# A change to a kernel

A Trainium2 kernel in raw Bass. Each change is traced through the code before it is run; then its result is given, and at the end why.

## The inputs

From the reference program:

~~~python
D_MODEL = 1024
BATCH = 1
SEQ = 1024
DEPTH = 1
DEC_BATCH = 8
DEC_SEQ = 1
PAST_LEN = 2048
PAGE_SIZE = 128
HEAD_DIM = 64
ATTN_WIDTH = D_MODEL // 2
N_HEADS = ATTN_WIDTH // HEAD_DIM
N_KV_HEADS = 2
Q_PER_KV = N_HEADS // N_KV_HEADS
KV_WIDTH = N_KV_HEADS * HEAD_DIM
WINDOW = 128
ROPE_THETA = 10000.0
LRU_WIDTH = D_MODEL - ATTN_WIDTH
LRU_HEADS = 8
LRU_BLOCK = LRU_WIDTH // LRU_HEADS
CONV_WIDTH = 4
LRU_C = 8.0
IN_WIDTH = ATTN_WIDTH + 2 * KV_WIDTH + 2 * LRU_WIDTH
SPLITS = [ATTN_WIDTH, ATTN_WIDTH + KV_WIDTH, ATTN_WIDTH + 2 * KV_WIDTH, ATTN_WIDTH + 2 * KV_WIDTH + LRU_WIDTH]
N_GROUPS = 4
EXPERTS_PER_GROUP = 8
TOP_K = 2
D_EXPERT = D_MODEL // 4
EPS = 1e-6
NEG_INF = -1e30
kernel_name = "hymba_rglru_swa_sink_hmoe_step"
~~~

The reference program's inputs, by name, type and shape:

~~~text
x_prompt: float32 [1, 1024, 1024]
x_sample: float32 [8, 1, 1024]
cache_k_win: float32 [1, 8, 128, 2, 64]
cache_v_win: float32 [1, 8, 128, 2, 64]
state_conv: float32 [1, 8, 3, 512]
state_lru_h: float32 [1, 8, 512]
ln1_g: float32 [1, 1024]
w_in: float32 [1, 1024, 1792]
w_conv: float32 [1, 4, 512]
b_conv: float32 [1, 512]
w_rg_a: float32 [1, 8, 64, 64]
b_rg_a: float32 [1, 512]
w_rg_x: float32 [1, 8, 64, 64]
b_rg_x: float32 [1, 512]
lru_lambda: float32 [1, 512]
attn_sinks: float32 [1, 8]
gn_attn: float32 [1, 512]
gn_lru: float32 [1, 512]
w_out: float32 [1, 1024, 1024]
ln2_g: float32 [1, 1024]
w_router_grp: float32 [1, 1024, 4]
b_router_grp: float32 [1, 4]
w_router_exp: float32 [1, 1024, 32]
b_router_exp: float32 [1, 32]
w_exp_gate: float32 [1, 4, 8, 1024, 256]
w_exp_up: float32 [1, 4, 8, 1024, 256]
w_exp_down: float32 [1, 4, 8, 256, 1024]
final_g: float32 [1024]
~~~

## The kernel

This version passes the check below. Parts that the changes do not touch are left out, as marked.

~~~python
from contextlib import ExitStack
import numpy as np
import concourse.bass as bass
from concourse import mybir
F32 = mybir.dt.float32
BF16 = mybir.dt.bfloat16
I32 = mybir.dt.int32
U32 = mybir.dt.uint32
ALU = mybir.AluOpType
ACT = mybir.ActivationFunctionType
AX_X = mybir.AxisListType.X
ds = bass.ds
P = 128
D_MODEL = 1024
KD = D_MODEL // P
SEQ = 1024
NDEC = 8
TOKENS = SEQ + NDEC
NPT = SEQ // P
NT = NPT + 1
# ... lines 21 to 26 left out
ATTN = N_HEADS * HEAD_DIM
KV = N_KV * HEAD_DIM
# ... lines 29 to 38 left out
NE = N_GROUPS * N_PER_GROUP
NR = N_GROUPS + NE
D_EXPERT = D_MODEL // 4
KF = D_EXPERT // P
TOPK = 2
CAP = P
SLOTS = 96
STRIP = 32
PER_E = SLOTS // STRIP
PER_R = P // STRIP
# ... lines 49 to 54 stand in the diff
GUW = KD * 2 * D_EXPERT
F_G, F_D = (NE - NG) % NG, (NE - ND) % ND
DNW = KF * D_MODEL
# ... lines 58 to 61 left out
GELU_A = 0.044715
C_W, C_B, C_BA, C_BX, C_LAM, C_GN, C_ST, C_H0 = 0, 4, 5, 6, 7, 8, 9, 33
# ... lines 64 to 70 stand in the diff
    def up(self):
        self.n += 1
        return 1
    def now(self):
        return self.base + self.n
    def at(self, base):
        self.base, self.n = base, 0
def build(nc, a):
# ... lines 79 to 84 stand in the diff
            return ctx.enter_context(nc.sbuf_tensor(name, shape, dt))
        def sem(name):
            return ctx.enter_context(nc.semaphore(name))
        class Region:
            def __init__(self, t):
                self.t, self.words, self.at = t, t.shape[-1], 0
            def cut(self, *shape):
                n = int(np.prod(shape))
                v = self.t[:, self.at:self.at + n]
                self.at += n
                assert self.at <= self.words, (self.at, self.words)
                if len(shape) == 2:
                    v = v.rearrange("p (a b) -> p a b", a=shape[0])
                if len(shape) == 3:
                    v = v.rearrange("p (a b c) -> p a b c", a=shape[0], b=shape[1])
                return v
            def phase(self, at=0):
                self.at = at
        PS = ctx.enter_context(nc.psum_tensor("PS", [P, 8, 512], F32))
        cst = sb("cst", [P, K_N])
# ... lines 105 to 107 left out
        g1 = sb("g1", [P, KD])
        gna = sb("gna", [P, NFT])
        sinkb = sb("sinkb", [P, N_HEADS])
        sinkc = sb("sinkc", [N_HEADS, 1])
        chp = sb("chp", [P, NFT, C_N])
        drv = sb("drv", [P, NFT, 4])
# ... lines 114 to 120 stand in the diff
        comb = sb("comb", [P, NT, 2])
        xin = sb("xin", [P, 2, D_MODEL])
        rot = sb("rot", [P, 2, ATTN + KV])
        smo = sb("smo", [P, NFT, O_N])
        ident = cst[:, K_ID:K_ID + P]
        upper = cst[:, K_UP:K_UP + P]
# ... lines 127 to 132 left out
        RB = Region(big[:, n_e + n_c:])
# ... lines 134 to 145 left out
        wgu = [big[:, i * GUW:(i + 1) * GUW] for i in range(2)]
# ... lines 147 to 162 left out
        RD = Region(sb("RD", [P, 9240])[:, :])
# ... lines 164 to 214 left out
        lev = RD.cut(MAXV, NE)
        lex = RD.cut(MAXV, NE)
# ... lines 217 to 223 stand in the diff
        RD.phase()
        RB.phase()
        yp = RB.cut(4, TOPK * D_MODEL)
        RD.phase()
        ob = RD.cut(2, D_MODEL)
        RD.phase(RD.words - D_MODEL)
# ... lines 230 to 240 stand in the diff
        cst_in = sem("cst_in")
        par_in = sem("par_in")
# ... lines 243 to 266 left out
        en_ok = sem("en_ok")
        kT_ok = sem("kT_ok")
        attn_ok = sem("attn_ok")
        sqa_ok = sem("sqa_ok")
        asq_ok = sem("asq_ok")
        asum_ok = sem("asum_ok")
        drv_ok = sem("drv_ok")
        expl_ok = sem("expl_ok")
        diag_ok = sem("diag_ok")
        rbc_ps = sem("rbc_ps")
        rbc_ok = sem("rbc_ok")
# ... lines 278 to 310 left out
        kwin_out = sem("kwin_out")
# ... lines 312 to 316 left out
        var2_ok = sem("var2_ok")
        rs2_ok = sem("rs2_ok")
# ... lines 319 to 325 stand in the diff
        top_ok = sem("top_ok")
        eexp_ok = sem("eexp_ok")
        M_ok = sem("M_ok")
        rk_ps = sem("rk_ps")
        idx_ok = sem("idx_ok")
# ... lines 331 to 336 stand in the diff
        xgT_ps = sem("xgT_ps")
        xga_ok = sem("xga_ok")
        xgd_ok = sem("xgd_ok")
        gu_ps = sem("gu_ps")
# ... lines 341 to 348 left out
        pidg_ok = sem("pidg_ok")
# ... lines 350 to 354 left out
        ob_ok = sem("ob_ok")
        gm0 = sem("gm0")
# ... lines 357 to 363 stand in the diff
        wxy_in = [sem("wxy_in0"), sem("wxy_in1")]
        xt_out = [sem("xt_out0"), sem("xt_out1")]
        scat = [sem("scat0"), sem("scat1")]
        gu_in = [sem("gu_in%d" % i) for i in range(NG)]
        dn_in = [sem("dn_in%d" % i) for i in range(ND)]
        f_done = sem("f_done")
        xg_in = [sem("xg_in0"), sem("xg_in1"), sem("xg_in2")]
# ... lines 371 to 374 left out
        def unit(n):
            return n, n % 2, n % 3, n // 2, n // 3
        def further(v):
            return v + NU, 0, 0, v + NU // 2, v + NU // 3
        def expert(r, j):
            return (PER_R * r + j) // PER_E
# ... lines 381 to 389 left out
        def alone(eng):
            eng.sem_inc(passed, 1)
        @block.sync
        def _(sp):
            def load_x(t, p, rows, sems):
                sp.dma_start(xin[0:rows, p, :], a["x"][ds(t * P, rows), :]).then_inc(sems[p], 16)
            load_x(0, 0, P, x_in)
            sp.dma_start(cst[:, 0:K_MASK], a["cst"][:, 0:K_MASK]).then_inc(id_in, 16)
# ... lines 398 to 401 left out
            sp.dma_start(cst[:, K_MASK:], a["cst"][:, K_MASK:]).then_inc(cst_in, 16)
# ... lines 403 to 421 left out
            sp.dma_start(a["p_k"], rot[:, 1, ATTN:]).then_inc(kwin_out, 16)
            sp.dma_start(a["p_v"], v_all[:, NPT, :]).then_inc(kwin_out, 16)
            sp.dma_start(a["s_k"][:, WINDOW - 1, :], rot[0:NDEC, 0, ATTN:]).then_inc(kwin_out, 16)
            sp.dma_start(a["s_v"][:, WINDOW - 1, :], v_all[0:NDEC, NT, :]).then_inc(kwin_out, 16)
# ... lines 426 to 440 left out
            load_x(NPT, 0, NDEC, x_in2)
            load_x(TURN[1], 1, P, x_in2)
            sp.wait_ge(lru_ok, NFT + 1)
# ... lines 444 to 450 stand in the diff
            def load_dn(e):
                sp.dma_start(wdn[e % ND], a["wexp"][e, :, GUW:]).then_inc(dn_in[e % ND], 16)
            sp.wait_ge(sa_pv, NDEC)
            sp.wait_ge(vnew_out, 16)
            sp.wait_ge(kwin_out, 64)
# ... lines 456 to 458 left out
            for i in range(NT):
                t, p = TURN[i], i % 2
                rows = P if t < NPT else NDEC
# ... lines 462 to 465 left out
                sp.dma_start(xtab[t * P:t * P + rows, :], xn[0:rows, p, :]).then_inc(xt_out[p], 16)
            sp.wait_ge(op_ps, 2 * NT)
            load_dn(1)
            load_gu(2)
            load_dn(2)
            load_gu(3)
            sp.wait_ge(xg_in[0], 16)
            load_dn(3)
            load_dn(4)
            gone = 0
            for r in range(NU):
                for e in range(NE):
                    if e + NG < NE and last_round(e) == r:
                        sp.wait_ge(gu_ps, r + 1)
                        load_gu(e + NG)
# ... lines 481 to 486 left out
            sp.wait_ge(gu_ps, last_round(NE - NG) + 1)
# ... lines 488 to 491 left out
            with sp.If(nv > 0):
                with sp.Fori(0, nv) as v:
                    e = sp.value_load(vtab[0:1, ds(v, 1)], min_val=0, max_val=NE - 1)
                    sp.wait_ge(f_done, v + 1)
                    sp.dma_start(wgu[F_G], a["wexp"][ds(e, 1), :, 0:GUW].rearrange("o p n -> (o p) n")).then_inc(gu_in[F_G], 16)
                    sp.dma_start(wdn[F_D], a["wexp"][ds(e, 1), :, GUW:].rearrange("o p n -> (o p) n")).then_inc(dn_in[F_D], 16)
# ... lines 498 to 501 left out
            def load_y(t):
                rows = rows_of(t)
# ... lines 504 to 507 left out
            for t in range(NT):
# ... lines 509 to 512 left out
                rows = rows_of(t)
                sp.dma_start(a["y"][t * P:t * P + rows, :], ob[0:rows, t % 2, :]).then_inc(o_out[t % 2], 16)
            sp.wait_ge(o_out[0], 16 * 5)
            sp.wait_ge(o_out[1], 16 * 4)
            sp.wait_ge(kwin_out, 64)
# ... lines 518 to 521 left out
        def _(pool):
# ... lines 523 to 527 left out
            pool.memset(v_all[:, 0, :], 0.0).then_inc(mem0, 1)
            pool.memset(mT_all[:, 0:NFT, SEQ:], 0.0).then_inc(mem0, 1)
# ... lines 530 to 535 stand in the diff
            def sum_squares(b):
                pool.wait_ge(sqa_ok, b + 1)
                h = sqa[:, b % 2]
                nc.gpsimd.tensor_tensor(h[:, 0:2, :], h[:, 0:2, :], h[:, 2:4, :], ALU.add).then_inc(asum_ok, 1)
                pool.wait_ge(asum_ok, b + 1)
                nc.gpsimd.tensor_tensor(asq[:, b * P:(b + 1) * P], h[:, 0, :], h[:, 1, :], ALU.add).then_inc(asq_ok, 1)
            def rstd(t):
                pool.wait_ge(x_var, t + 1)
                root(rsx[:, t:t + 1], varx[:, t:t + 1], x_rstd)
# ... lines 545 to 551 left out
            pool.wait_ge(attn_ok, NPT)
# ... lines 553 to 573 left out
            def scatter(i):
                t, p = TURN[i], i % 2
                rows = P if t < NPT else NDEC
# ... lines 577 to 608 stand in the diff
                    pool.wait_ge(yo_out[p2], 16 * r2)
                nc.gpsimd.tensor_copy(pids[:, p2, :], lists[:, ds(col, 1), 1]).then_inc(pids_ok, 1)
# ... lines 611 to 613 left out
                alone(pool)
                pool.indirect_dma_start(ypair, bass.IndirectOffsetOnAxis(pids[:, p2, :].bitcast(U32), 0),
# ... lines 616 to 644 stand in the diff
                root(rs3[:, ds(t, 1)], ss3[:, ds(t, 1)], rs3_ok)
        @block.scalar
        def _(act):
            A = nc.scalar.activation
# ... lines 649 to 656 left out
            def softmax(b):
                act.wait_ge(nmax_ok, b + 1)
                A(es, dsink, ACT.Exp).then_inc(es_ok, 1)
                for h in range(N_HEADS):
                    e = E[:, h // 2, (h % 2) * 256:(h % 2 + 1) * 256]
                    A(e, e, ACT.Exp, bias=nm[:, h:h + 1], accum_out=rs[:, h:h + 1]).then_inc(exp_ok, 1)
            def evict_qkv(t):
# ... lines 664 to 667 left out
                if t < NPT:
                    A(u_sb[:, 0:ATTN], PS[:, 4, :], ACT.Copy, scale=rsx[:, t:t + 1])
                    A(u_sb[:, ATTN:], PS[:, 5, 0:KV], ACT.Copy, scale=rsx[:, t:t + 1]).then_inc(u_ok, 1)
                    A(v_all[:, t + 1, :], PS[:, 5, KV:2 * KV], ACT.Copy, scale=rsx[:, t:t + 1]).then_inc(v_ok, 1)
# ... lines 672 to 675 left out
                A(u_sb[0:NDEC, 3 * DQ:], PS[96:96 + NDEC, 4, 0:ATTN + KV - 3 * DQ], ACT.Copy, scale=r8).then_inc(u_ok, 1)
                A(v_all[0:NDEC, t + 1, :], PS[96:96 + NDEC, 4, ATTN + KV - 3 * DQ:DQ], ACT.Copy, scale=r8).then_inc(v_ok, 1)
            act.wait_ge(g1_in, 16)
            act.wait_ge(mem0, 7)
            def square_x(t):
# ... lines 681 to 683 left out
                A(junk[:, :], xin[:, t % 2, :], ACT.Square, accum_out=ssx[:, t:t + 1]).then_inc(x_sq, 1)
            def evict_q(t):
                act.wait_ge(qkT_ps, 2 * t + 1)
                A(qT.rearrange("q a c -> q (a c)"), PS[:, 7, :], ACT.Copy, scale=HEAD_DIM ** -0.5).then_inc(qT_ok, 1)
# ... lines 688 to 695 left out
            for t in range(1, NT):
# ... lines 697 to 703 left out
                for q in (0, 2, 3):
                    act.wait_ge(pt_ps, 2 * b + 1 + q // 2)
                    A(PT[:, q, :], PS[:, q, :], ACT.Copy).then_inc(pta_ok, 1)
# ... lines 707 to 710 left out
                A(sqa[:, b % 2].rearrange("q a c -> q (a c)"), PS[:, 6, :], ACT.Square).then_inc(sqa_ok, 1)
            act.wait_ge(par_in, 16 * 9)
            act.wait_ge(sa_s, 1 + 8 + 1)
            A(saS[0:8, :], saS[0:8, :], ACT.Exp)
            A(sa_es[0:8, :], sa_mx[0:8, :], ACT.Exp, bias=sinkc[:, :], scale=-1.0).then_inc(sa_e, 1)
            act.wait_ge(expl_ok, 1)
            A(drv[:, :, 0], drv[:, :, 0], ACT.Exp, scale=-1.0).then_inc(drv_ok, 1)
            act.wait_ge(sa_m, 2)
# ... lines 719 to 725 stand in the diff
                act.wait_ge(pool_done, 2 * f + 1)
                A(inn, yb, ACT.Square).then_inc(y2_ok, 1)
                for c in range(3):
# ... lines 729 to 732 left out
                    A(trs[:, cols], PS[:, 6, 0:CHUNK], ACT.Tanh, bias=dv[:, 0:1], scale=0.5).then_inc(gate_ok, 1)
                    act.wait_ge(gt_ps, 6 * f + 2 * c + 2)
                    A(tib[:, cols], PS[:, 7, 0:CHUNK], ACT.Tanh, bias=dv[:, 1:2], scale=0.5).then_inc(gate_ok, 1)
                act.wait_ge(gate_ok, 6 * f + 6 + 1)
                A(wv, trs, ACT.Exp, bias=dv[:, 3:4], scale=dv[:, 3:4]).then_inc(a_ok, 1)
                act.wait_ge(a_ok, f + 1)
                A(trs, trs, ACT.Tanh, bias=dv[:, 2:3], scale=dv[:, 2:3]).then_inc(s_ok, 1)
                act.wait_ge(inn_ok, f + 1)
                A(inn, inn, ACT.Tanh, scale=GELU_C).then_inc(th_ok, 1)
                act.wait_ge(s_ok, f + 2)
                A(sqh, trs, ACT.Sqrt, scale=0.25).then_inc(sqrt_ok, 1)
                act.wait_ge(out_ok, f + 1)
                A(sqb, yb, ACT.Square).then_inc(sqb_ok, 1)
# ... lines 746 to 757 left out
            for i in range(NT):
                t = TURN[i]
                rows = P if t < NPT else NDEC
                act.wait_ge(x2_ok, 2 * i + 2)
                act.wait_ge(ss2_ok, i + 1)
                A(junk[0:rows, :], x2_all[0:rows, t, :], ACT.Square, accum_out=ss2[0:rows, t:t + 1]).then_inc(ss2_ok, 1)
                if i >= 1:
                    act.wait_ge(r_ps, i)
                for half in range(2):
# ... lines 767 to 772 left out
                    A(xT2[:, 4 * half:4 * half + 4, 0:rows], src.rearrange("q (a c) -> q a c", a=4), ACT.Copy).then_inc(xT2a_ok, 1)
                act.wait_ge(lgx_ok, i + 1)
# ... lines 775 to 788 stand in the diff
                    act.wait_ge(yo_out[p2], 16 * r2)
                act.wait_ge(y_ps, 2 * n + 1)
                A(yo[:, p2, 0:512], PS[:, 5, :], ACT.Copy).then_inc(yoa_ok, 1)
            def unit_hT(u):
                n, p2, p3, r2, r3 = u
# ... lines 794 to 807 stand in the diff
            act.wait_ge(vtab_ok, 1)
            nv = act.value_load(vtab[0:1, 2 * MAXV:2 * MAXV + 1], min_val=0, max_val=MAXV)
            with act.If(nv > 0):
                with act.Fori(0, nv) as v:
                    unit_x(further(v))
# ... lines 813 to 816 left out
            with act.Fori(0, NT) as t:
                act.wait_ge(x3_ok, t + 1)
                act.wait_ge(ss3_ok, t + 1)
                A(junk[:, :], x2_all[:, ds(t, 1), :].rearrange("q o c -> q (o c)"), ACT.Square,
                  accum_out=ss3[:, ds(t, 1)]).then_inc(ss3_ok, 1)
        @block.vector
        def _(dve):
# ... lines 824 to 832 left out
            def variance(t):
                dve.wait_ge(x_sq, t + 1)
                V.tensor_scalar(varx[:, t:t + 1], ssx[:, t:t + 1], 1.0 / D_MODEL, EPS, ALU.mult, ALU.add).then_inc(x_var, 1)
# ... lines 836 to 894 left out
            dve.wait_ge(o_ps, NPT)
# ... lines 896 to 910 left out
            dve.wait_ge(asq_ok, NPT)
# ... lines 912 to 939 left out
            dve.wait_ge(drv_ok, 1)
# ... lines 941 to 980 left out
            with dve.Fori(0, NFT) as f:
# ... lines 982 to 986 left out
                V.tensor_copy(dv, drv[:, ds(f, 1), :].rearrange("q o c -> q (o c)")).then_inc(cp_ok, 1)
# ... lines 988 to 1057 left out
            for n in range(2):
                cols = slice(512 * n, 512 * n + 512)
                V.tensor_tensor(x2_all[0:NDEC, NPT, cols], decA[:, cols], decL[:, cols], ALU.add).then_inc(x2_ok, 1)
# ... lines 1061 to 1072 left out
            def variance2(i):
                t = TURN[i]
                dve.wait_ge(ss2_ok, i + 2)
                V.tensor_scalar(var2[:, t:t + 1], ss2[:, t:t + 1], 1.0 / D_MODEL, EPS, ALU.mult, ALU.add).then_inc(var2_ok, 1)
            def norm2(i):
                t, p = TURN[i], i % 2
                rows = P if t < NPT else NDEC
# ... lines 1080 to 1087 left out
            def choose(i):
# ... lines 1089 to 1105 left out
                V.tensor_scalar(ohg, cst[:, K_IE:K_IE + 4], sc[:, 4:5], None, ALU.is_equal).then_inc(dve_done, dq.up())
# ... lines 1107 to 1121 left out
                V.tensor_scalar(sc[:, 4:5], sc[:, 4:5], float(N_PER_GROUP), None, ALU.mult).then_inc(dve_done, dq.up())
# ... lines 1123 to 1125 left out
                V.tensor_scalar(rr[:, 3, :], rr[:, 0, :], float(CAP * MAXC - SLOTS), float(P * NU - SLOTS), ALU.mult, ALU.add).then_inc(dve_done, dq.up())
                for k in range(TOPK):
                    V.tensor_scalar(oh[:, k, :], cst[:, K_IE:K_IE + NE], rr[:, 0, k:k + 1], None, ALU.is_equal).then_inc(dve_done, dq.up())
# ... lines 1129 to 1131 left out
                V.tensor_scalar(M, M, cst[:, K_VALID + t:K_VALID + t + 1], None, ALU.mult).then_inc(M_ok, 1)
# ... lines 1133 to 1140 left out
                V.tensor_copy(comb[:, t, 0:1], sc[:, 7:8]).then_inc(dve_done, dq.up())
                V.tensor_tensor(comb[:, t, 1:2], sc[:, 7:8], sc[:, 3:4], ALU.mult).then_inc(dve_done, dq.up())
            def place(i, between=None):
# ... lines 1144 to 1150 left out
                V.tensor_tensor(jnk32, oh, rk.rearrange("q (o c) -> q o c", o=1).to_broadcast([P, TOPK, NE]), ALU.mult).then_inc(dve_done, dq.up())
# ... lines 1152 to 1154 left out
                V.scalar_tensor_tensor(rr[:, 2, :], rr[:, 1, :], float(SLOTS), rr[:, 3, :], ALU.is_ge, ALU.mult).then_inc(dve_done, dq.up())
                V.scalar_tensor_tensor(rr[:, 1, :], rr[:, 0, :], float(SLOTS), rr[:, 1, :], ALU.mult, ALU.add).then_inc(dve_done, dq.up())
                dve.wait_ge(dve_done, dq.now())
                V.tensor_tensor(vpos[:, 0, :], rr[:, 1, :], rr[:, 2, :], ALU.add).then_inc(dve_done, dq.up())
# ... lines 1159 to 1167 stand in the diff
            variance2(0)
            norm2(0)
# ... lines 1170 to 1201 left out
            V.tensor_tensor(lev, incl.rearrange("q (o c) -> q o c", o=1).to_broadcast([P, MAXV, NE]),
                                    bc(cst[:, K_IV:K_IV + MAXV], NE), ALU.is_le).then_inc(dve_done, dq.up())
# ... lines 1204 to 1209 left out
            V.tensor_tensor(ev[:, 1, :], cst[:, K_IV:K_IV + MAXV], ev[:, 1, :], ALU.subtract).then_inc(dve_done, dq.up())
            dve.wait_ge(dve_done, dq.now())
            V.scalar_tensor_tensor(ev[:, 1, :], ev[:, 0, :], float(MAXC), ev[:, 1, :], ALU.mult, ALU.add).then_inc(dve_done, dq.up())
            dve.wait_ge(dve_done, dq.now())
            V.tensor_scalar(ev[:, 1, :], ev[:, 1, :], float(NU), float(NCOL - 1), ALU.add, ALU.min).then_inc(dve_done, dq.up())
            V.tensor_scalar(ev[:, 0, :], ev[:, 0, :], float(NE - 1), None, ALU.min).then_inc(dve_done, dq.up())
# ... lines 1216 to 1222 left out
            V.memset(jnk32, 0.0).then_inc(cnt_ok, 1)
            def unit_h(u):
                n, p2, p3, r2, r3 = u
                dve.wait_ge(th2_ok, n + 1)
                V.scalar_tensor_tensor(hh[:, p2, :], hh[:, p2, :], 1.0, PS[:, 2 + p2, 0:D_EXPERT], ALU.add, ALU.mult)\
                    .then_inc(hg_ok, 1)
                dve.wait_ge(hg_ok, n + 1)
                V.scalar_tensor_tensor(hh[:, p2, :], hh[:, p2, :], 0.5, PS[:, 2 + p2, D_EXPERT:2 * D_EXPERT], ALU.mult,
# ... lines 1231 to 1251 stand in the diff
            with dve.If(nv > 0):
                with dve.Fori(0, nv) as v:
                    unit_x(further(v))
                    unit_h(further(v))
                    unit_y(further(v))
                dve.wait_ge(vtab_ok, 1)
# ... lines 1258 to 1265 stand in the diff
                if t >= 2:
                    dve.wait_ge(o_out[t % 2], 16 * (t // 2))
                V.scalar_tensor_tensor(ob[:, t % 2, :], x2_all[:, t, :], rs3[:, t:t + 1], gfb, ALU.mult, ALU.mult)\
                    .then_inc(ob_ok, 1)
            def mean(t):
                dve.wait_ge(ss3_ok, t + 2)
                V.tensor_scalar(ss3[:, t:t + 1], ss3[:, t:t + 1], 1.0 / D_MODEL, EPS, ALU.mult, ALU.add).then_inc(var3_ok, 1)
# ... lines 1273 to 1282 left out
        def _(pe):
            MM, TR = nc.tensor.matmul, nc.tensor.transpose
# ... lines 1285 to 1323 left out
            def turn_e(b):
                for lo in range(2):
                    for k in range(4):
                        h = 4 * lo + k
                        pe.wait_ge(en_ok, 8 * b + h + 1)
                        for kk in range(2):
                            at = (h % 2) * 256 + kk * P
# ... lines 1331 to 1345 left out
            def turn_qk(t):
# ... lines 1347 to 1353 left out
                TR(PS[:, 0, 0:P], rot[:, t % 2, ATTN:], ident).then_inc(qkT_ps, 1)
# ... lines 1355 to 1379 left out
            MM(PS[:, 2, 0:P], ones[:, :], dg[:, 1024:1024 + P], start=True, stop=True).then_inc(rbc_ps, 1)
            pe.wait_ge(rbc_ok, 1)
            pe.wait_ge(attn_ok, NPT)
            pe.wait_ge(sqa_ok, NPT)
# ... lines 1384 to 1452 left out
            def turn_x2(i, half):
# ... lines 1454 to 1459 left out
                for k in range(4 * half, 4 * half + 4):
                    at = slice((k % 4) * P, (k % 4 + 1) * P)
                    if t == NPT:
                        o = MM(PS[:, 7, 8 * k:8 * k + 8], x2_all[0:NDEC, t, k * P:(k + 1) * P], ident[0:8, 0:8],
                               start=True, stop=True)
                    else:
                        o = TR(PS[:, t_bank(i, half), at], x2_all[:, t, k * P:(k + 1) * P], ident)
                o.then_inc(xT2_ps, 1)
# ... lines 1468 to 1474 stand in the diff
                for k in range(KD):
                    if k % 4 == 0:
                        pe.wait_ge(xT2a_ok, 2 * i + k // 4 + 1)
                    o = MM(PS[0:rows, 4, 0:NR], xT2[:, k, 0:rows], wr[:, k, :], start=(k == 0), stop=(k == KD - 1))
                o.then_inc(r_ps, 1)
            def ranks(i):
# ... lines 1481 to 1484 left out
                MM(PS[:, 5, NE:2 * NE], ones[:, :], M, start=True, stop=True).then_inc(rk_ps, 1)
# ... lines 1486 to 1493 left out
            pe.wait_ge(asq_ok, NPT)
# ... lines 1495 to 1504 left out
            for t in range(NT):
                rows = P if t < NPT else NDEC
                at = slice(t * P, t * P + rows)
# ... lines 1508 to 1546 left out
            router(NT - 1)
            ranks(NT - 1)
# ... lines 1549 to 1573 stand in the diff
                n, p2, p3, r2, r3 = u
                for e in range(expert(n, 0), expert(n, PER_R - 1) + 1):
                    pe.wait_ge(dn_in[e % ND], 16 * (e // ND) + 16)
                pe.wait_ge(hTa_ok, n + 1)
                for half in range(2):
                    pe.wait_ge(yod_ok if half else yoa_ok, n + 1)
                    for k in range(KF):
                        at = k * D_MODEL + half * 512
                        for j in range(PER_R):
                            own = slice(STRIP * j, STRIP * j + STRIP)
                            o = MM(PS[own, 5 + half, :], hT[:, p2, k, own], wdn[expert(n, j) % ND][:, at:at + 512],
                                   start=(k == 0), stop=(k == KF - 1))
                    o.then_inc(y_ps, 1)
            def unit_gu(u):
                n, p2, p3, r2, r3 = u
# ... lines 1589 to 1598 stand in the diff
                n, p2, p3, r2, r3 = u
                pe.wait_ge(h_ok, n + 1)
                for k in range(KF):
                    o = TR(PS[:, 4, k * P:(k + 1) * P], hh[:, p2, k * P:(k + 1) * P], ident)
                o.then_inc(hT_ps, 1)
            def unit_y(u):
                n, p2, p3, r2, r3 = u
                pe.wait_ge(dn_in[F_D], 16 * (n - NU) + 16 * (len(range(F_D, NE, ND)) + 1))
                pe.wait_ge(hTa_ok, n + 1)
                for half in range(2):
                    pe.wait_ge(yod_ok if half else yoa_ok, n + 1)
                    for k in range(KF):
                        at = k * D_MODEL + half * 512
# ... lines 1612 to 1625 stand in the diff
            pe.wait_ge(vtab_ok, 1)
            nv = pe.value_load(vtab[0:1, 2 * MAXV:2 * MAXV + 1], min_val=0, max_val=MAXV)
            with pe.If(nv > 0):
                with pe.Fori(0, nv) as v:
                    unit_x(further(v))
# ... lines 1631 to 1633 left out
                    pe.wait_ge(y_ps, 2 * v + 2 * NU + 2)
                    pe.sem_inc(f_done, 1)
                pe.wait_ge(vtab_ok, 1)
def constants():
# ... lines 1638 to 1646 left out
    for t in range(NT):
        pos = t * P + np.arange(P) if t < NPT else np.full(P, PAST_LEN)
        ang = pos.astype(np.float32)[:, None] * inv.astype(np.float32)[None, :]
        c[:, K_CS + 64 * t:K_CS + 64 * t + 32] = np.cos(ang)
        c[:, K_CS + 64 * t + 32:K_CS + 64 * t + 64] = np.sin(ang)
    c[:, K_THR:K_THR + 8] = SLOTS + CAP * np.arange(8)
    c[:, K_IE:K_IE + NE] = np.arange(NE)
# ... lines 1654 to 1661 stand in the diff
    pair = [0, 4, 1, 5, 2, 6, 3, 7]
    cst, pay = constants()
    w_in = n["w_in"][0]
    q = w_in[:, :ATTN].reshape(D_MODEL, N_HEADS, HEAD_DIM)[:, pair].reshape(D_MODEL, ATTN)
    wqkv = np.concatenate([q, w_in[:, ATTN:QKV]], 1)
# ... lines 1667 to 1675 left out
    def chan(v):
        return v.reshape(NFT, P, -1).transpose(1, 0, 2)
    chp = np.concatenate([
        chan(n["w_conv"][0].T), chan(n["b_conv"][0]), chan(n["b_rg_a"][0]), chan(n["b_rg_x"][0]), chan(n["lru_lambda"][0]),
        chan(n["gn_lru"][0]), chan(n["state_conv"][0].transpose(2, 1, 0).reshape(LRU, 24)), chan(n["state_lru_h"][0].T)], 2)
# ... lines 1681 to 1687 stand in the diff
    out = {
        "x": np.concatenate([n["x_prompt"][0], n["x_sample"][:, 0]], 0),
        "cst": cst, "payload": pay, "g1": n["ln1_g"][0].reshape(KD, P).T, "g2c": n["ln2_g"][0].reshape(KD, P).T, "gna": gna,
        "sinkc": n["attn_sinks"][0][pair][:, None], "sinks": n["attn_sinks"][0], "chp": chp,
        "wr": tiles(np.concatenate([n["w_router_grp"][0], n["w_router_exp"][0]], 1)),
# ... lines 1693 to 1701 left out
def kernel(**inputs):
# ... lines 1703 to 1711 left out
    def rows(lo, hi):
# ... lines 1713 to 1720 left out
~~~

## The check

Each version is built for the chip and then run in the instruction-level simulator with its race detector on. The run must end, and the outputs must be finite and agree with the reference within bounds. A version can fail by a data race, a semaphore race, a deadlock, NaN or inf, wrong values, a read of memory that it has not written, or a refusal by the build. The simulator fills memory that was never written with NaN and refuses most reads of bytes that still belong to an earlier tile.

## Change 1, to the kernel above

~~~diff
--- before.py
+++ after.py
@@ -49,6 +49,9 @@
 NU = NE * SLOTS // P
 MAXC = -(-(TOKENS - SLOTS) // CAP)
 NCOL = NU + NE * MAXC
+NQ = P // STRIP
+CHUNK_D = D_MODEL // NQ
+NSTRIP = PER_R * NU
 MAXV = TOPK * TOKENS // (SLOTS + 1) + 1
 NG = 4
 ND = 5
@@ -64,7 +67,8 @@
 C_N = 41
 O_XS, O_HS, O_XL, O_HL, O_N = 0, 8, 16, 19, 20
 K_ID, K_UP, K_MASK, K_CS, K_THR, K_IE, K_IV, K_VALID = 0, 128, 256, 1280, 1856, 1864, 1896, 1920
-K_N = 1920 + NT
+K_Q = 1920 + NT
+K_N = K_Q + 1
 class Count:
     def __init__(self):
         self.base, self.n = 0, 0
@@ -79,6 +83,7 @@
     xtab = nc.dram_tensor("xtab", (TOKENS, D_MODEL), F32).ap()
     ypair = nc.dram_tensor("ypair", (TOPK * TOKENS, D_MODEL), F32).ap()
     rowlist = nc.dram_tensor("rowlist", (CAP * NCOL, 2), I32).ap()
+    toklist = nc.dram_tensor("toklist", (STRIP * PER_R * NCOL, 1), I32).ap()
     vnew = nc.dram_tensor("vnew", (NDEC, KV), F32).ap()
     with ExitStack() as ctx:
         def sb(name, shape, dt=F32):
@@ -114,7 +119,7 @@
         wr = sb("wr", [P, KD, NR])
         brb = sb("brb", [P, NR])
         g2c = sb("g2c", [P, KD])
-        payload = sb("payload", [P, NT, 4], I32)
+        payload = sb("payload", [P, NT, 5], I32)
         stat = sb("stat", [P, 12, NT])
         ssx, varx, rsx, val, ral, vll, rll, ss2, var2, rs2 = (stat[:, i, :] for i in range(10))
         ss3, rs3 = stat[:, 10, :], stat[:, 11, :]
@@ -217,7 +222,8 @@
         ev = RD.cut(2, MAXV)
         RD.phase()
         xg = RD.cut(3, D_MODEL)
-        xgT = RD.cut(2, KD, P)
+        xgT = RD.cut(2, D_MODEL)
+        xgU = xgT.rearrange("p b (k c) -> p b k c", k=KD)
         hh = RD.cut(2, D_EXPERT)
         hT = RD.cut(2, KF, P)
         yo = RD.cut(2, D_MODEL)
@@ -230,11 +236,14 @@
         gfb = RD.cut(D_MODEL)
         blank = gfb[:, D_MODEL - 2 * NCOL:].bitcast(I32).rearrange("p (n c) -> p n c", c=2)
         lists = rot[:, 0, 0:2 * NCOL].bitcast(I32).rearrange("p (n c) -> p n c", c=2)
+        tl = rot[:, 1, 0:NSTRIP].bitcast(I32)
+        pid = rot[:, 1, NSTRIP:2 * NSTRIP].bitcast(I32)
         junk = sb("junk", [P, D_MODEL], BF16)
         idxg = sb("idxg", [P, 8], U32)
         idxp = sb("idxp", [P, 8], U32)
         idxs = sb("idxs", [P, 2, 2], U32)
-        vpos = sb("vpos", [P, 3, 2], I32)
+        idxt = sb("idxt", [P, 2, 2], U32)
+        vpos = sb("vpos", [P, 5, 2], I32)
         pidg = sb("pidg", [P, 3, 1], I32)
         pids = sb("pids", [P, 2, 1], I32)
         vtab = sb("vtab", [1, 2 * MAXV + 2], I32)
@@ -319,7 +328,6 @@
         xn_ok = sem("xn_ok")
         xT2_ps = sem("xT2_ps")
         xT2a_ok = sem("xT2a_ok")
-        wr_ok = sem("wr_ok")
         r_ps = sem("r_ps")
         lgx_ok = sem("lgx_ok")
         ege_ok = sem("ege_ok")
@@ -331,6 +339,8 @@
         dec_ok = sem("dec_ok")
         lists_init = sem("lists_init")
         lists_in = sem("lists_in")
+        tscat = sem("tscat")
+        tl_in = sem("tl_in")
         cnt_ok = sem("cnt_ok")
         vtab_ok = sem("vtab_ok")
         passed = sem("passed")
@@ -357,7 +367,6 @@
         dve_done = sem("dve_done")
         pool_done = sem("pool_done")
         g_free = sem("g_free")
-        x3a = sem("x3a")
         gf_in = sem("gf_in")
         x_in = [sem("x_in0"), sem("x_in1")]
         x_in2 = [sem("x_in2_0"), sem("x_in2_1")]
@@ -444,7 +453,7 @@
             sp.dma_start(a["rec"], smo[:, :, :]).then_inc(smo_out, 16)
             sp.wait_ge(ss_ps, 2)
             sp.dma_start(g2b, a["g2"].partition_broadcast(P)).then_inc(pre_in, 16)
-            sp.wait_ge(lists_init, 16)
+            sp.wait_ge(lists_init, 32)
             sp.dma_start(gfb, a["gf"].partition_broadcast(P)).then_inc(gf_in, 16)
             def load_gu(e):
                 sp.dma_start(wgu[e % NG], a["wexp"][e, :, 0:GUW]).then_inc(gu_in[e % NG], 16)
@@ -530,6 +539,7 @@
             pool.memset(blank, NOROW).then_inc(gm0, 1)
             pool.wait_ge(gm0, 1)
             pool.dma_start(rowlist.rearrange("(p n) c -> p n c", p=CAP), blank).then_inc(lists_init, 16)
+            pool.dma_start(toklist.rearrange("(p n c) o -> p n (c o)", p=P, c=2), blank[:, 0:NCOL // 2, :]).then_inc(lists_init, 16)
             def root(out, var, signal):
                 nc.gpsimd.tensor_tensor(out, var, mhalf[:, 0:1], ALU.pow).then_inc(signal, 1)
             pool.wait_ge(mem0, 7)
@@ -577,32 +587,40 @@
                 pool.wait_ge(idx_ok, i + 1)
                 alone(pool)
                 for k in range(TOPK):
+                    pool.indirect_dma_start(toklist, bass.IndirectOffsetOnAxis(idxt[0:rows, p, k:k + 1], 0),
+                                            payload[0:rows, t, 4:5], None).then_inc(tscat, 16)
+                for k in range(TOPK):
                     pool.indirect_dma_start(rowlist, bass.IndirectOffsetOnAxis(idxs[0:rows, p, k:k + 1], 0),
                                             payload[0:rows, t, 2 * k:2 * k + 2], None).then_inc(scat[p], 16)
-            pool.wait_ge(lists_init, 16)
+            pool.wait_ge(lists_init, 32)
             root2(0)
             for i in range(1, NT):
                 root2(i)
                 scatter(i - 1)
             scatter(NT - 1)
-            pool.wait_ge(scat[0], 32 * 5)
-            pool.wait_ge(scat[1], 32 * 4)
-            pool.wait_ge(kwin_out, 64)
-            pool.dma_start(lists, rowlist.rearrange("(p n) c -> p n c", p=CAP)).then_inc(lists_in, 16)
             pool.wait_ge(r_ps, NT)
             for p in range(2):
                 pool.wait_ge(xt_out[p], 16 * (5 - p))
-            pool.wait_ge(lists_in, 16)
-            def gather(u, col):
-                n, p2, p3, r2, r3 = u
-                if not isinstance(n, int) or n >= 3:
-                    pool.wait_ge(xgT_ps, 2 * n - 4)
-                nc.gpsimd.tensor_copy(pidg[:, p3, :], lists[:, ds(col, 1), 0]).then_inc(pidg_ok, 1)
-                pool.wait_ge(pidg_ok, n + 1)
+            pool.wait_ge(tl_in, 16 * NQ)
+            nc.gpsimd.tensor_scalar(pid, tl, cst[:, K_Q:K_Q + 1], None, ALU.add).then_inc(gm0, 1)
+            pool.wait_ge(gm0, 2)
+            def gather(n):
+                p3 = n % 3
+                if n >= 3:
+                    pool.wait_ge(xgd_ok, n - 2)
                 alone(pool)
-                pool.indirect_dma_start(xg[:, p3, :], None, xtab,
-                                        bass.IndirectOffsetOnAxis(pidg[:, p3, :].bitcast(U32), 0),
-                                        bounds_check=TOKENS - 1, oob_is_err=False).then_inc(xg_in[p3], 16)
+                for j in range(PER_R):
+                    pool.indirect_dma_start(xg[:, p3, j * CHUNK_D:(j + 1) * CHUNK_D], None,
+                                            xtab.rearrange("t (q e) -> (t q) e", q=NQ),
+                                            bass.IndirectOffsetOnAxis(pid[:, PER_R * n + j:PER_R * n + j + 1].bitcast(U32), 0),
+                                            bounds_check=NQ * TOKENS - 1, oob_is_err=False).then_inc(xg_in[p3], 16)
+            def gather_rows(v, col):
+                nc.gpsimd.tensor_copy(pidg[:, 0, :], lists[:, ds(col, 1), 0]).then_inc(pidg_ok, 1)
+                pool.wait_ge(pidg_ok, v + 1)
+                alone(pool)
+                pool.indirect_dma_start(xg[:, 0, :], None, xtab,
+                                        bass.IndirectOffsetOnAxis(pidg[:, 0, :].bitcast(U32), 0),
+                                        bounds_check=TOKENS - 1, oob_is_err=False).then_inc(xg_in[0], 16)
             def spread(u, col):
                 n, p2, p3, r2, r3 = u
                 if not isinstance(n, int) or n >= 2:
@@ -616,29 +634,31 @@
                                         yo[:, p2, :], None,
                                         bounds_check=TOPK * TOKENS - 1, oob_is_err=False).then_inc(yo_out[p2], 16)
             for n in range(3):
-                gather(unit(n), n)
+                gather(n)
+            pool.wait_ge(lists_in, 16)
             for n in range(NU):
                 if n + 3 < NU:
-                    gather(unit(n + 3), n + 3)
+                    gather(n + 3)
                 if n + 3 == NU:
                     pool.wait_ge(vtab_ok, 1)
                     col = pool.value_load(vtab[0:1, MAXV:MAXV + 1], min_val=0, max_val=NCOL - 1)
-                    gather(further(0), col)
+                    pool.wait_ge(xgd_ok, NU - 2)
+                    gather_rows(0, col)
                 spread(unit(n), n)
             nv = pool.value_load(vtab[0:1, 2 * MAXV:2 * MAXV + 1], min_val=0, max_val=MAXV)
             with pool.If(nv > 0):
                 with pool.Fori(0, nv) as v:
                     col = pool.value_load(vtab[0:1, ds(v + MAXV + 1, 1)], min_val=0, max_val=NCOL - 1)
-                    pool.wait_ge(xgT_ps, 2 * v + 2 * NU + 2)
-                    gather(further(v + 1), col)
+                    pool.wait_ge(xgT_ps, 2 * v + 2)
+                    gather_rows(v + 1, col)
                     col = pool.value_load(vtab[0:1, ds(v + MAXV, 1)], min_val=0, max_val=NCOL - 1)
                     spread(further(v), col)
                     pool.wait_ge(yo_out[0], 16 * v + 16 * (NU // 2 + 1))
-                    pool.wait_ge(xg_in[0], 16 * v + 16 * (NU // 3 + 2))
+                    pool.wait_ge(xg_in[0], 16 * v + 16 * (PER_R * (NU // 3) + 2))
                 pool.wait_ge(vtab_ok, 1)
             for p in range(2):
                 pool.wait_ge(yo_out[p], 16 * (NU // 2))
-            pool.wait_ge(xg_in[0], 16 * (NU // 3 + 1))
+            pool.wait_ge(xg_in[0], 16 * (PER_R * (NU // 3) + 1))
             pool.memset(junk[:, 0:2], 0.0).then_inc(g_free, 1)
             with pool.Fori(0, NT) as t:
                 pool.wait_ge(var3_ok, t + 1)
@@ -719,7 +739,7 @@
             A(saP[:, 0:NFT * NDEC], saT.rearrange("q a b -> q (a b)"), ACT.Square).then_inc(sa_sq, 1)
             for k in range(KD):
                 o = A(wr[:, k, :], wr[:, k, :], ACT.Copy, scale=g2c[:, k:k + 1])
-            o.then_inc(wr_ok, 1)
+            o.then_inc(drv_ok, 1)
             act.wait_ge(rbc_ok, 1)
             with act.Fori(0, NFT) as f:
                 act.wait_ge(y_ok, 3 * f + 4)
@@ -775,14 +795,22 @@
                 A(eg, lg[:, 0:4], ACT.Exp, bias=sc[:, 0:1], accum_out=sc[:, 1:2]).then_inc(ege_ok, 1)
                 act.wait_ge(top_ok, i + 1)
                 A(sc[:, 3:4], toe[:, 1:2], ACT.Exp, bias=sc[:, 2:3]).then_inc(eexp_ok, 1)
+            act.wait_ge(kwin_out, 64)
+            act.wait_ge(tscat, 32 * NT)
+            for q in range(NQ):
+                act.dma_start(tl[STRIP * q:STRIP * q + STRIP, :], toklist.rearrange("(i m) o -> i (m o)", i=STRIP)[:, 0:NSTRIP])\
+                    .then_inc(tl_in, 16)
+            act.wait_ge(scat[0], 32 * 5)
+            act.wait_ge(scat[1], 32 * 4)
+            act.dma_start(lists, rowlist.rearrange("(p n) c -> p n c", p=CAP)).then_inc(lists_in, 16)
             def unit_th(u):
                 n, p2, p3, r2, r3 = u
                 act.wait_ge(gu_ps, n + 1)
                 A(hh[:, p2, :], PS[:, 2 + p2, 0:D_EXPERT], ACT.Tanh, scale=0.5).then_inc(th2_ok, 1)
             def unit_x(u):
                 n, p2, p3, r2, r3 = u
-                act.wait_ge(xgT_ps, 2 * n + 1)
-                A(xgT[:, p2, 0:4, :], PS[:, 0, :].rearrange("q (a c) -> q a c", a=4), ACT.Copy).then_inc(xga_ok, 1)
+                act.wait_ge(xgT_ps, 2 * (n - NU) + 1)
+                A(xgU[:, p2, 0:4, :], PS[:, 0, :].rearrange("q (a c) -> q a c", a=4), ACT.Copy).then_inc(xga_ok, 1)
             def unit_y(u):
                 n, p2, p3, r2, r3 = u
                 if not isinstance(n, int) or n >= 2:
@@ -794,14 +822,10 @@
                 act.wait_ge(hT_ps, n + 1)
                 A(hT[:, p2, :, :], PS[:, 4, 0:2 * P].rearrange("q (a c) -> q a c", a=2), ACT.Copy).then_inc(hTa_ok, 1)
             act.wait_ge(cnt_ok, 1)
-            unit_x(unit(0))
             unit_th(unit(0))
-            unit_x(unit(1))
             unit_hT(unit(0))
             for n in range(NU - 1):
                 unit_th(unit(n + 1))
-                if n + 2 < NU:
-                    unit_x(unit(n + 2))
                 unit_y(unit(n))
                 unit_hT(unit(n + 1))
             unit_y(unit(NU - 1))
@@ -1159,9 +1183,13 @@
                 dve.wait_ge(dve_done, dq.now())
                 V.tensor_scalar(vpos[:, 1, :], vpos[:, 0, :], 7, None, ALU.logical_shift_right).then_inc(dve_done, dq.up())
                 V.tensor_scalar(vpos[:, 2, :], vpos[:, 0, :], P - 1, None, ALU.bitwise_and).then_inc(dve_done, dq.up())
+                V.tensor_scalar(vpos[:, 3, :], vpos[:, 0, :], 5, None, ALU.logical_shift_right).then_inc(dve_done, dq.up())
+                V.tensor_scalar(vpos[:, 4, :], vpos[:, 0, :], STRIP - 1, None, ALU.bitwise_and).then_inc(dve_done, dq.up())
                 dve.wait_ge(dve_done, dq.now())
                 if i >= 2:
                     dve.wait_ge(scat[p], 32 * (i // 2))
+                    dve.wait_ge(tscat, 32 * (i - 1))
+                V.scalar_tensor_tensor(idxt[:, p, :], vpos[:, 4, :], float(PER_R * NCOL), vpos[:, 3, :], ALU.mult, ALU.add)
                 V.scalar_tensor_tensor(idxs[:, p, :], vpos[:, 2, :], float(NCOL), vpos[:, 1, :], ALU.mult, ALU.add)\
                     .then_inc(idx_ok, 1)
             x2_half(1, 0)
@@ -1231,21 +1259,26 @@
                                        ALU.mult).then_inc(h_ok, 1)
             def unit_x(u):
                 n, p2, p3, r2, r3 = u
-                dve.wait_ge(xgT_ps, 2 * n + 2)
-                V.tensor_copy(xgT[:, p2, 4:8, :], PS[:, 1, :].rearrange("q (a c) -> q a c", a=4)).then_inc(xgd_ok, 1)
+                dve.wait_ge(xgT_ps, 2 * (n - NU) + 2)
+                V.tensor_copy(xgU[:, p2, 4:8, :], PS[:, 1, :].rearrange("q (a c) -> q a c", a=4)).then_inc(xgd_ok, 1)
             def unit_y(u):
                 n, p2, p3, r2, r3 = u
                 if not isinstance(n, int) or n >= 2:
                     dve.wait_ge(yo_out[p2], 16 * r2)
                 dve.wait_ge(y_ps, 2 * n + 2)
                 V.tensor_copy(yo[:, p2, 512:1024], PS[:, 6, :]).then_inc(yod_ok, 1)
-            unit_x(unit(0))
+            def turn(n):
+                dve.wait_ge(xg_in[n % 3], 16 * PER_R * (n // 3 + 1))
+                if n >= 2:
+                    dve.wait_ge(gu_ps, n - 1)
+                V.transpose(xgT[:, n % 2, :], xg[:, n % 3, :].rearrange("p (j c k) -> p j k c", j=PER_R, k=KD)).then_inc(xgd_ok, 1)
+            turn(0)
+            turn(1)
             unit_h(unit(0))
-            unit_x(unit(1))
             for n in range(NU - 1):
+                if n + 2 < NU:
+                    turn(n + 2)
                 unit_h(unit(n + 1))
-                if n + 2 < NU:
-                    unit_x(unit(n + 2))
                 unit_y(unit(n))
             unit_y(unit(NU - 1))
             nv = dve.value_load(vtab[0:1, 2 * MAXV:2 * MAXV + 1], min_val=0, max_val=MAXV)
@@ -1258,8 +1291,8 @@
             def add_y(t):
                 dve.wait_ge(yp_in[t % 4], 16 * (t // 4 + 1))
                 x2 = x2_all[:, t, :]
-                V.scalar_tensor_tensor(x2, yp[:, t % 4, 0:D_MODEL], comb[:, t, 0:1], x2, ALU.mult, ALU.add).then_inc(x3a, 1)
-                dve.wait_ge(x3a, t + 1)
+                V.scalar_tensor_tensor(x2, yp[:, t % 4, 0:D_MODEL], comb[:, t, 0:1], x2, ALU.mult, ALU.add).then_inc(dve_done, dq.up())
+                dve.wait_ge(dve_done, dq.now())
                 V.scalar_tensor_tensor(x2, yp[:, t % 4, D_MODEL:], comb[:, t, 1:2], x2, ALU.mult, ALU.add).then_inc(x3_ok, 1)
             def finish(t):
                 dve.wait_ge(rs3_ok, t + 1)
@@ -1468,7 +1501,7 @@
             def router(i):
                 rows = P if TURN[i] < NPT else NDEC
                 if i == 0:
-                    pe.wait_ge(wr_ok, 1)
+                    pe.wait_ge(drv_ok, 2)
                     pe.wait_ge(dec_ok, 1)
                 else:
                     pe.wait_ge(M_ok, i)
@@ -1549,25 +1582,23 @@
             pe.wait_ge(cnt_ok, 1)
             def unit_x(u):
                 n, p2, p3, r2, r3 = u
-                pe.wait_ge(xg_in[p3], 16 * r3 + 16)
-                if not isinstance(n, int) or n > 0:
-                    pe.wait_ge(xga_ok, n)
-                    pe.wait_ge(xgd_ok, n)
+                pe.wait_ge(xg_in[0], 16 * (n - NU) + 16 * (PER_R * (NU // 3) + 1))
+                pe.wait_ge(xgd_ok, n)
+                xp = xg[:, 0, :].rearrange("p (c k) -> p k c", k=KD)
                 for k in range(KD):
-                    o = TR(PS[:, k // 4, (k % 4) * P:(k % 4 + 1) * P], xg[:, p3, k * P:(k + 1) * P], ident)
+                    o = TR(PS[:, k // 4, (k % 4) * P:(k % 4 + 1) * P], xp[:, k], ident)
                     if k % 4 == 3:
                         o.then_inc(xgT_ps, 1)
             def round_gu(u):
                 n, p2, p3, r2, r3 = u
                 for e in range(expert(n, 0), expert(n, PER_R - 1) + 1):
                     pe.wait_ge(gu_in[e % NG], 16 * (e // NG) + 16)
-                pe.wait_ge(xga_ok, n + 1)
+                pe.wait_ge(xgd_ok, n + 1)
                 for k in range(KD):
-                    if k == 4:
-                        pe.wait_ge(xgd_ok, n + 1)
                     for j in range(PER_R):
                         own = slice(STRIP * j, STRIP * j + STRIP)
-                        o = MM(PS[own, 2 + p2, :], xgT[:, p2, k, own], wgu[expert(n, j) % NG][:, k * 512:(k + 1) * 512],
+                        at = j * CHUNK_D + k * STRIP
+                        o = MM(PS[own, 2 + p2, :], xgT[:, p2, at:at + STRIP], wgu[expert(n, j) % NG][:, k * 512:(k + 1) * 512],
                                start=(k == 0), stop=(k == KD - 1))
                 o.then_inc(gu_ps, 1)
             def round_y(u):
@@ -1589,10 +1620,10 @@
                 pe.wait_ge(gu_in[F_G], 16 * (n - NU) + 16 * (len(range(F_G, NE, NG)) + 1))
                 for k in range(KD):
                     if k == 0:
-                        pe.wait_ge(xga_ok, n + 1)
+                        pe.wait_ge(xga_ok, n - NU + 1)
                     if k == 4:
                         pe.wait_ge(xgd_ok, n + 1)
-                    o = MM(PS[:, 2 + p2, :], xgT[:, p2, k, :], wgu[F_G][:, k * 512:(k + 1) * 512],
+                    o = MM(PS[:, 2 + p2, :], xgU[:, p2, k, :], wgu[F_G][:, k * 512:(k + 1) * 512],
                            start=(k == 0), stop=(k == KD - 1))
                 o.then_inc(gu_ps, 1)
             def unit_hT(u):
@@ -1612,14 +1643,10 @@
                         o = MM(PS[:, 5 + half, :], hT[:, p2, k, :], wdn[F_D][:, at:at + 512],
                                start=(k == 0), stop=(k == KF - 1))
                     o.then_inc(y_ps, 1)
-            unit_x(unit(0))
             round_gu(unit(0))
-            unit_x(unit(1))
             unit_hT(unit(0))
             for n in range(NU - 1):
                 round_gu(unit(n + 1))
-                if n + 2 < NU:
-                    unit_x(unit(n + 2))
                 round_y(unit(n))
                 unit_hT(unit(n + 1))
             round_y(unit(NU - 1))
@@ -1654,8 +1681,9 @@
     c[:, K_IV:K_IV + MAXV] = np.arange(MAXV)
     c[:, K_VALID:K_VALID + NT] = 1.0
     c[NDEC:, K_VALID + NPT] = 0.0
+    c[:, K_Q] = np.arange(P) // STRIP
     tok = (np.arange(NT)[None, :] * P + np.arange(P)[:, None]).astype(np.int32)
-    pay = np.stack([tok, 2 * tok, tok, 2 * tok + 1], -1).astype(np.int32)
+    pay = np.stack([tok, 2 * tok, tok, 2 * tok + 1, NQ * tok], -1).astype(np.int32)
     return c, pay
 def layout(inputs):
     n = {k: np.asarray(v) for k, v in inputs.items()}
@@ -1681,7 +1709,8 @@
     gna = n["gn_attn"][0].reshape(N_HEADS, HEAD_DIM)[pair].reshape(NFT, P).T
     wo = n["w_out"][0]
     woa = wo[:ATTN].reshape(N_HEADS, HEAD_DIM, D_MODEL)[pair].reshape(ATTN, D_MODEL)
-    wgu = np.concatenate([n["w_exp_gate"][0], n["w_exp_up"][0]], -1).reshape(NE, KD, P, 2 * D_EXPERT)
+    wgu = np.concatenate([n["w_exp_gate"][0], n["w_exp_up"][0]], -1)
+    wgu = wgu.reshape(NE, P, KD, 2 * D_EXPERT).transpose(0, 2, 1, 3)
     wd = n["w_exp_down"][0].reshape(NE, KF, P, D_MODEL)
     wexp = np.concatenate([wgu.transpose(0, 2, 1, 3).reshape(NE, P, -1), wd.transpose(0, 2, 1, 3).reshape(NE, P, -1)], 2)
     ck, cv = n["cache_k_win"][0], n["cache_v_win"][0]
~~~

### Trace

1. Hunks in order.
 - Constants: `NQ`=4, `CHUNK_D`=256, `NSTRIP`=96. From the code `NU`=24, `MAXC`=8, `NCOL`=280.
 - `K_Q` adds one column to `cst`. `toklist` is a new DRAM list of 32\*4\*280=35840 int32. `payload` gains a fifth entry.
 - `xgT` is flat and `xgU` is its old view. `tl` and `pid` lie in `rot[:, 1]`. `idxt` is added and `vpos` has five rows.
 - Semaphores: `wr_ok` and `x3a` go; `tscat` and `tl_in` come. `lists_init` counts to 32.
 - Pool: a second blank store, scatter into `toklist` on `tscat`, four gathers per round into `xg[:, p3]` on `xg_in[p3]`, and `gather_rows` for overflow.
 - Scalar: issues the loads of `tl` and `lists`; its static `unit_x` calls go.
 - Vector: `idxt` in `place`, `turn(n)` with `V.transpose`, `add_y` on `dve_done`.
 - Tensor: static transposes go; `round_gu` reads 32-column pieces; overflow counts are rebased.
 - Host: `NQ * tok` payload, gate/up weight rows regrouped as `p*8+k`.

2. Do the token-list indices agree? For position `pos`, `idxt = (pos & 31)*1120 + (pos >> 5)`. The largest position is below 280\*128, so the strip number is at most 1119 and the index stays inside 35840. The load views `"(i m) o -> i (m o)"` with i=32, m=1120 and keeps 96 columns, which are the strips of the 24 static rounds. Four copies fill the four quadrants of `tl`. The blank store has 35840/256=140 pairs per partition, which matches `blank[:, 0:NCOL // 2, :]`. The indices close.

3. Does the gather plus transpose give the right layout? `pid` is 4\*tok+q on partition 32q+i, so `xg[32q+i, 256j+e]` is feature 256q+e of strip 4n+j, row i. `"p (j c k) -> p j k c"` takes e=8c+k. Block (j,k) transposed within its quadrant lands at partition 32q+c, column 256j+32k+i, holding feature 8(32q+c)+k. `round_gu` reads `at = j * CHUNK_D + k * STRIP`, 32 columns, and the host's `reshape(NE, P, KD, ...)` gives weight row 8p+k. The values agree, and the Trainium skill's VectorE page says its transpose works on 32x32 blocks. The overflow path uses `"p (c k) -> p k c"` and the same feature order.

4. Are `xg` and `xgT` reused safely? `gather(3)` waits `xgd_ok` 1, set by `turn(0)`; `gather(23)` waits 21, set by `turn(20)`. `turn(2)` waits `gu_ps` 1, round 0; `turn(23)` waits 22, round 21. `turn(n)` waits `xg_in[n%3]` at 64\*(n//3+1), and the next set on that semaphore is issued only after that turn signals. So each `turn` wait takes the full total of what has been issued. These close, and Vector, Tensor and Pool show no cycle: `turn(2)` needs only round 0.

5. Overflow counts. `xg_in[0]` gets 8 static sets of 64, which is 512, and then 16. Tensor's wait at v=0 is 16\*33=528, as is Pool's final wait; the loop's last wait is 16\*34 at v=0, after the next gather. `xgT_ps` starts at 0, so 2v+2 is right. Removing `pe.wait_ge(xga_ok, n)` looks dangerous for bank 0, but `unit_gu` already waits `xga_ok` at `n - NU + 1` on Tensor in the previous trip. It closes.

6. Merged semaphores. `drv_ok` gets its second increment from Scalar's `wr` scaling; Vector wants 1 and Tensor wants 2. Both increments come from one strict FIFO queue, so no mix-up arises. `dve_done` in `add_y` uses `dq.up()` and `dq.now()` as `place` does. `gm0` reaches 2 only through the `pid` instruction. `lists_init` is waited at its whole total of 32. All sound.

7. `rot` reuse: the Scalar DMAs into `tl` follow `act.wait_ge(kwin_out, 64)`, so the stores out of `rot` have landed. `act.wait_ge(tscat, 32 * NT)` is 288, the whole total. `lists` follows 32\*5 and 32\*4 on `scat`. These closing totals are unambiguous. `pid` ends at word 192 of a 640-word row.

8. Is the other wait on `tscat` a total? Vector in `place(i)`: `dve.wait_ge(tscat, 32 * (i - 1))`, protecting `idxt[:, p, :]` from the scatter of i-2. Take i=2: it wants 32. `place(1)` has signalled `idx_ok` 2, so Pool may already have issued `scatter(0)` and `scatter(1)`: four DMAs on `tscat` with 64 increments possible. `scatter(i)` waits only `idx_ok` and never `tscat`. Thus the 32 may be filled partly by `scatter(1)`. At i=5 the wait is 128 with up to 160 issued. The last, i=8, wants 224 with up to 256 issued.

9. Does the preceding wait repair step 8? `dve.wait_ge(scat[p], 32 * (i // 2))` at i=2 needs the row-list scatters of `scatter(0)`, issued after its token scatters on the same queue. The DMA page of the Trainium skill says a semaphore write lands after earlier writes of that SDMA engine, so on the chip the bytes are probably safe. Taken alone, without that preceding wait on `scat[p]`, the wait on `tscat` is one that different increments can meet. The same page warns that DMAs in flight sharing one semaphore can satisfy a partial count early and asks for one per in-flight slot. `scat` is split by parity for exactly such a wait; `tscat` is not.

10. Which unchanged waits see the new increments? In the SP block `sp.wait_ge(xg_in[0], 16)` stands before `load_dn(3)`. Formerly round 0 was one gather and 16 was its completion. Now `gather(0)` issues four DMAs, j=0..3, all `.then_inc(xg_in[p3], 16)`, with no wait between them. The count goes to 64, and 16 can be made of four engine increments from each DMA, or of any other mixture. No line orders the four gathers against each other.

11. Does the stale wait matter for memory? What `wdn[3]` and `wdn[4]` overlay is in left-out lines, so a data fault cannot be claimed. Any increment at all shows Pool passed its `r_ps`, `xt_out` and `tl_in` waits. As a semaphore use, however, 16 out of 64 concurrent increments names no particular DMA. Nothing printed before it on SP waits for the other three.

12. Remaining places. `idxt` is written without a signal before `idxs`, on the same in-order Vector queue, and its operands follow `dve.wait_ge(dve_done, dq.now())`. `NOROW` is not printed, so the out-of-range test after adding q cannot be checked by number. The legality of the differing in and out ranks of `V.transpose` is likewise not decided by a printed line; the element counts match at 1024.

13. Weighing. Layout, counts and buffer reuse hold. Two partial waits on shared DMA semaphores likely do not: `tscat` at 32\*(i-1), met first, and `xg_in[0]` at 16, where one round now always issues four DMAs on the semaphore. Forecast: the race detector reports a semaphore race, most likely on `tscat` and otherwise on `xg_in[0]`.

Verdict before the run: it fails with a semaphore race (chance of passing: 17 in 100).

### Result

The version failed with a semaphore race.

~~~text
SemaphoreRace: SP (I-175) waits for semaphore $245 xg_in0 >= 16, which can be met by Pool (I-633) (incremented it to 16) and also by Pool (I-642) (incremented it to 64): on hardware the wait may pass after either.
~~~

## Trying a fix

Steps 10 and 8. The message is step 10: SP's `xg_in[0]` wait at 16 can end on I-633 or I-642, while `gather(0)` brings 64. It has to take all `16 * PER_R`. Step 8's `tscat` wait is a partial count too; making Pool wait for the earlier sets needs no further semaphore.

~~~diff
--- before.py
+++ after.py
@@ -479,5 +479,5 @@
             load_dn(2)
             load_gu(3)
-            sp.wait_ge(xg_in[0], 16)
+            sp.wait_ge(xg_in[0], 16 * PER_R)
             load_dn(3)
             load_dn(4)
@@ -585,4 +585,6 @@
                 t, p = TURN[i], i % 2
                 rows = P if t < NPT else NDEC
+                if i >= 1:
+                    pool.wait_ge(tscat, 32 * i)
                 pool.wait_ge(idx_ok, i + 1)
                 alone(pool)
~~~

At 64 SP has counted all of `gather(0)`; `gather(3)` follows `turn(0)`, which waited for the same 64. Pool now issues `scatter(i-1)` only after `tscat` reached 32*(i-1), the count that `place(i)` wants, so its increments come after the counted ones. Pool waits only for its own earlier DMAs, so no cycle arises. The risk is a second fault hidden so far, in `V.transpose` or the new layout; passing is more likely than not. Chance of passing: 77 in 100.

The patched version failed with a data race.

~~~text
RaceCondition: Single-core race (core 0)
WRITE(RD) without proper synchronization with prior op WRITE(RD) which is DVE instruction #896, but this WRITE is only synchronized with DVE instructions through #895.
Prior Instruction I-3610 : DVE Memset wait:S[op_ps]>=18 out=[dt.float32@RD_set+4896:[[9240, 128], [1, 64]]] mode=Const constant=0  update:S[cnt_ok]++1
Current Instruction I-3614 : DVE StreamTranspose wait:S[xg_in1]>=64 out=[dt.float32@RD_set+4096:[[9240, 128], [1, 1024]]] in=[dt.float32@RD_set+1024:[[9240, 128], [256, 4], [1, 8], [8, 32]]]  update:S[xgd_ok]++1
~~~

### A second try, on top of the first

The first fault is gone and a hidden one shows. I-3610 is `V.memset(jnk32, 0.0)`, which writes `RD` words 4896 to 4959 and signals `cnt_ok`. I-3614 is `turn(1)`, whose `xgT[:, 1]` fills words 4096 to 5119, over the same bytes. It waits only for `xg_in1` at 64, and the gathers need nothing of the memset, so the Vector queue alone orders the two writes. Before the change Vector's `unit_x` waited `xgT_ps`, which Tensor raised only after `pe.wait_ge(cnt_ok, 1)`; the move of the transpose to Vector removed that path. Tensor and Scalar still wait for `cnt_ok`. Vector needs the same wait before `turn(0)`, which covers every turn; `turn(2)` and later also wait `gu_ps`.

~~~diff
--- before.py
+++ after.py
@@ -1275,4 +1275,5 @@
                     dve.wait_ge(gu_ps, n - 1)
                 V.transpose(xgT[:, n % 2, :], xg[:, n % 3, :].rearrange("p (j c k) -> p j k c", j=PER_R, k=KD)).then_inc(xgd_ok, 1)
+            dve.wait_ge(cnt_ok, 1)
             turn(0)
             turn(1)
~~~

`cnt_ok` gets its increment from the memset, earlier on the same queue, so the wait ends without help from another engine and orders both `turn(0)` and `turn(1)` behind it. No count changes and no cycle is added. Later turns are ordered through `gu_ps` and `xgd_ok`. What remains is a fault that this one hid: the values out of `V.transpose`, or the overflow loop, neither yet shown to be right by a run. Chance of passing: 82 in 100.

The patched version passed the check.

The pass confirms that the three waits together satisfy the check; the patched version was not run on a chip. They cure both reported faults. The Pool wait on `tscat` was never tested alone. It holds each token scatter set until the previous set has landed, so two such sets no longer overlap. The `cnt_ok` wait also holds back `turn(0)`, whose words 3072 to 4095 of `RD` do not meet the memset's; only `turn(1)` was reported.

## Why change 1 failed

The first message shows its rule: where nothing orders the increments, two different sets of them must not each be able to meet the same wait. An increment that the wait did not count is safe when it is ordered after the wait, or after the increments that the wait counted; the other three gathers of round 0 were ordered after neither. The DMA page of the Trainium skill agrees: DMAs in flight on one semaphore can fill a partial count early. In the passing kernel one gather made the whole 16 that SP waits for before `load_dn(3)`.

The second fault has its own rule: on the Vector engine too, a write over bytes that an earlier instruction writes needs a wait that covers that instruction or an explicit drain between the two. Queue order is not enough for the check.

Harm on a chip is unclear (not run). Any increment of `xg_in[0]` already proves that Pool passed `r_ps`, `xt_out` and `tl_in`, and what `wdn[3]` and `wdn[4]` overlay is left out.

The trace in hindsight. Step 10 decided the reported fault, and it holds. Step 13's forecast "most likely on `tscat`" is false: the checker reported `xg_in0`, which the trace ranked second. Its "met first" is true as order: `gather(0)` follows `tl_in`, whose loads follow `act.wait_ge(tscat, 32 * NT)`, so every `tscat` wait in `place` is passed earlier.

Step 13's "buffer reuse hold" is false, and step 4's "These close" is too wide. Step 4 asked only what guards `xgT` from round to round, and missed the first write of `turn(1)`, which covers the memset's bytes. The place of `jnk32` is left out, but the loss of Vector's path through `cnt_ok` could be read from the diff.

The `tscat` wait of step 8 was not the one reported, and both runs of a patched version had its added wait; the old form was not refused in the first run, which passed every `tscat` wait in `place` before `gather(0)`. Step 11 rested on left-out lines. Step 12 left open `NOROW` and the ranks of `V.transpose`; the patched version touches neither and passed.

To carry over. When one DMA per round becomes several on the same semaphore, find every wait on that semaphore, on other engines too, and rescale it to the whole burst; where bursts may overlap, give each slot its own semaphore or issue a burst only after the earlier one's count. When work moves to another engine, list the waits that its old place supplied, and restore those that still order reused memory.
